# Reordering of attention start-up, first layer-norm square roots and first expert-block transposes across TensorE and ScalarE

A Trainium2 kernel in raw Bass, reviewed for correctness before it was run.

## The reference

~~~python
import jax, jax.numpy as jnp
from jax import lax
import numpy as np
D_MODEL = 1024
BATCH = 1
SEQ = 256
DEPTH = 2
GRID_W = 64
CTX_LEN = 256
LN_EPS = 1e-5
D_CONV = 512
CONV_WIDTH = 31
N_Q_HEADS = 8
N_KV_HEADS = 2
HEAD_DIM = 64
WINDOW = 128
BLOCK = 128
ROPE_BASE = 10000.0
D_ATTN = N_Q_HEADS * HEAD_DIM
D_KV = N_KV_HEADS * HEAD_DIM
N_MLSTM_HEADS = 4
MLSTM_HEAD_DIM = 128
D_MLSTM = N_MLSTM_HEADS * MLSTM_HEAD_DIM
CHUNK = 64
N_GATE_COLS = 2 * 2 * N_MLSTM_HEADS
N_BRANCHES = 3
IN_SPLITS = (2 * D_CONV, D_ATTN, D_KV, D_KV, D_MLSTM, D_MLSTM, D_MLSTM, D_MLSTM, N_GATE_COLS, N_BRANCHES * D_MODEL)
D_IN = 2 * D_CONV + D_ATTN + 2 * D_KV + 4 * D_MLSTM + N_GATE_COLS + N_BRANCHES * D_MODEL
N_EXPERTS = 16
N_GROUPS = 4
EXPERTS_PER_GROUP = N_EXPERTS // N_GROUPS
TOP_K = 2
D_EXPERT = 512
kernel_name = "hybrid_conv_swa_mlstm_moe_dit"
def layer_norm(x, g, b):
    xf = x.astype(jnp.float32)
    mu = xf.mean(-1, keepdims=True)
    var = jnp.square(xf - mu).mean(-1, keepdims=True)
    y = (xf - mu) * lax.rsqrt(var + LN_EPS)
    return (y * g.astype(jnp.float32) + b.astype(jnp.float32)).astype(x.dtype)
def split_in(p):
    offs, acc = [], 0
    for s in IN_SPLITS[:-1]:
        acc += s
        offs.append(acc)
    return jnp.split(p, offs, axis=-1)
def conv_module(a_in, w, b, g, beta):
    val, gate = jnp.split(a_in, 2, axis=-1)
    u = val * jax.nn.sigmoid(gate)
    pad = CONV_WIDTH // 2
    y = lax.conv_general_dilated(u, w[:, None, :], window_strides=(1,), padding=[(pad, pad)],
                                 dimension_numbers=("NWC", "WIO", "NWC"), feature_group_count=D_CONV) + b
    return jax.nn.silu(layer_norm(y, g, b * 0 + beta) if False else layer_norm(y, g, beta))
def rope_half(u, pos):
    nf = u.shape[-1] // 2
    inv = ROPE_BASE ** (-jnp.arange(nf, dtype=jnp.float32) / nf)
    ang = pos.astype(jnp.float32)[:, None] * inv[None, :]
    cos = jnp.cos(ang)[None, :, None, :]
    sin = jnp.sin(ang)[None, :, None, :]
    u1 = u[..., :nf].astype(jnp.float32)
    u2 = u[..., nf:].astype(jnp.float32)
    return jnp.concatenate([u1 * cos - u2 * sin, u1 * sin + u2 * cos], axis=-1).astype(u.dtype)
def axial_rope(t, row_pos, col_pos):
    half = t.shape[-1] // 2
    return jnp.concatenate([rope_half(t[..., :half], row_pos), rope_half(t[..., half:], col_pos)], axis=-1)
def sink_softmax(scores, sink):
    m = sink
    for s in scores:
        m = jnp.maximum(m, s.max(-1, keepdims=True))
    ex = [jnp.exp(s - m) for s in scores]
    denom = jnp.exp(sink - m)
    for e in ex:
        denom = denom + e.sum(-1, keepdims=True)
    return [e / denom for e in ex]
def banded_attention(q, k, v, kc, vc, sink):
    B, S, H, Dh = q.shape
    G = H // N_KV_HEADS
    nb = S // BLOCK
    scale = Dh ** -0.5
    qb = q.reshape(B, nb, BLOCK, N_KV_HEADS, G, Dh)
    def band(t):
        tb = t.reshape(B, nb, BLOCK, N_KV_HEADS, Dh)
        tp = jnp.pad(tb, ((0, 0), (1, 1), (0, 0), (0, 0), (0, 0)))
        return jnp.concatenate([tp[:, :-2], tp[:, 1:-1], tp[:, 2:]], axis=2)
    kb, vb = band(k), band(v)
    s_loc = jnp.einsum("bnqhgd,bnkhd->bnhgqk", qb, kb).astype(jnp.float32) * scale
    blk = jnp.arange(nb)[:, None]
    qpos = blk * BLOCK + jnp.arange(BLOCK)[None, :]
    kpos = blk * BLOCK - BLOCK + jnp.arange(3 * BLOCK)[None, :]
    valid = ((jnp.abs(qpos[:, :, None] - kpos[:, None, :]) <= WINDOW)
             & (kpos[:, None, :] >= 0) & (kpos[:, None, :] < S))
    s_loc = jnp.where(valid[None, :, None, None], s_loc, -jnp.inf)
    s_ctx = jnp.einsum("bnqhgd,blhd->bnhgql", qb, kc).astype(jnp.float32) * scale
    sink_l = jnp.broadcast_to(sink.astype(jnp.float32).reshape(1, 1, N_KV_HEADS, G, 1, 1), s_loc.shape[:-1] + (1,))
    p_loc, p_ctx = sink_softmax([s_loc, s_ctx], sink_l)
    o = (jnp.einsum("bnhgqk,bnkhd->bnqhgd", p_loc.astype(v.dtype), vb)
         + jnp.einsum("bnhgql,blhd->bnqhgd", p_ctx.astype(vc.dtype), vc))
    return o.reshape(B, S, H * Dh)
def context_attention(qc, kc, vc, sink):
    B, L, H, Dh = qc.shape
    G = H // N_KV_HEADS
    qg = qc.reshape(B, L, N_KV_HEADS, G, Dh)
    s = jnp.einsum("bqhgd,bkhd->bhgqk", qg, kc).astype(jnp.float32) * (Dh ** -0.5)
    sink_l = jnp.broadcast_to(sink.astype(jnp.float32).reshape(1, N_KV_HEADS, G, 1, 1), s.shape[:-1] + (1,))
    (p,) = sink_softmax([s], sink_l)
    o = jnp.einsum("bhgqk,bkhd->bqhgd", p.astype(vc.dtype), vc)
    return o.reshape(B, L, H * Dh)
def mlstm_scan(q, k, v, ig, lf, state):
    B, T, H, dh = q.shape
    nc = T // CHUNK
    tril = jnp.tril(jnp.ones((CHUNK, CHUNK), dtype=bool))
    def to_chunks(t):
        return jnp.moveaxis(t.reshape((B, nc, CHUNK) + t.shape[2:]), 1, 0)
    def step(carry, inp):
        C, n, m = carry
        qc, kc, vc, igc, lfc = inp
        b = jnp.cumsum(lfc, axis=1)
        log_d = b[:, :, None, :] - b[:, None, :, :] + igc[:, None, :, :]
        log_d = jnp.where(tril[None, :, :, None], log_d, -jnp.inf)
        inter = b + m[:, None, :]
        m_out = jnp.maximum(inter, log_d.max(axis=2))
        w_intra = jnp.exp(log_d - m_out[:, :, None, :])
        w_inter = jnp.exp(inter - m_out)
        qk = jnp.einsum("bjhd,bshd->bjsh", qc, kc) * w_intra
        num = jnp.einsum("bjsh,bshe->bjhe", qk, vc) + w_inter[..., None] * jnp.einsum("bjhd,bhde->bjhe", qc, C)
        den = qk.sum(axis=2) + w_inter * jnp.einsum("bjhd,bhd->bjh", qc, n)
        h = num / jnp.maximum(jnp.abs(den), jnp.exp(-m_out))[..., None]
        b_last = b[:, -1, :]
        log_w = b_last[:, None, :] - b + igc
        m_new = jnp.maximum(b_last + m, log_w.max(axis=1))
        w_s = jnp.exp(log_w - m_new[:, None, :])
        decay = jnp.exp(b_last + m - m_new)
        C_new = decay[..., None, None] * C + jnp.einsum("bsh,bshd,bshe->bhde", w_s, kc, vc)
        n_new = decay[..., None] * n + jnp.einsum("bsh,bshd->bhd", w_s, kc)
        return (C_new, n_new, m_new), h
    xs = (to_chunks(q), to_chunks(k), to_chunks(v), to_chunks(ig), to_chunks(lf))
    state, h = lax.scan(step, state, xs)
    h = jnp.moveaxis(h, 0, 1).reshape(B, T, H, dh)
    return h, state
def mlstm_bidir(q, k, v, gates, init_fwd, init_bwd):
    ig_f, lf_f = gates[:, :, 0, 0], jax.nn.log_sigmoid(gates[:, :, 0, 1])
    ig_b, lf_b = gates[:, :, 1, 0], jax.nn.log_sigmoid(gates[:, :, 1, 1])
    h_f, st_f = mlstm_scan(q, k, v, ig_f, lf_f, init_fwd)
    fl = lambda t: jnp.flip(t, axis=1)
    h_b, st_b = mlstm_scan(fl(q), fl(k), fl(v), fl(ig_b), fl(lf_b), init_bwd)
    return h_f + fl(h_b), st_f, st_b
def head_norm(h, g):
    mu = h.mean(-1, keepdims=True)
    var = jnp.square(h - mu).mean(-1, keepdims=True)
    y = (h - mu) * lax.rsqrt(var + LN_EPS)
    return y.reshape(h.shape[:2] + (-1,)) * g.astype(jnp.float32)
def token_mixer(u, uc, row_pos, col_pos, w_in, conv_w, conv_b, conv_ln_g, conv_ln_b, w_a_out, attn_sink,
                w_b_out, mlstm_gate_b, mlstm_norm_g, w_c_out, w_out, need_ctx_out):
    B, S, _ = u.shape
    L = uc.shape[1]
    a_in, q, k, v, mq, mk, mv, mo, mg, bg = split_in(u @ w_in)
    a_in_c, q_c, k_c, v_c, mq_c, mk_c, mv_c, mo_c, mg_c, bg_c = split_in(uc @ w_in)
    qh = axial_rope(q.reshape(B, S, N_Q_HEADS, HEAD_DIM), row_pos, col_pos)
    kh = axial_rope(k.reshape(B, S, N_KV_HEADS, HEAD_DIM), row_pos, col_pos)
    vh = v.reshape(B, S, N_KV_HEADS, HEAD_DIM)
    kch = k_c.reshape(B, L, N_KV_HEADS, HEAD_DIM)
    vch = v_c.reshape(B, L, N_KV_HEADS, HEAD_DIM)
    y_b = banded_attention(qh, kh, vh, kch, vch, attn_sink)
    def heads(t, T):
        return t.reshape(B, T, N_MLSTM_HEADS, MLSTM_HEAD_DIM).astype(jnp.float32)
    k_scale = MLSTM_HEAD_DIM ** -0.5
    gb = mlstm_gate_b.astype(jnp.float32)
    g_lat = mg.astype(jnp.float32).reshape(B, S, 2, 2, N_MLSTM_HEADS) + gb
    g_ctx = mg_c.astype(jnp.float32).reshape(B, L, 2, 2, N_MLSTM_HEADS) + gb
    zero = (jnp.zeros((B, N_MLSTM_HEADS, MLSTM_HEAD_DIM, MLSTM_HEAD_DIM), jnp.float32),
            jnp.zeros((B, N_MLSTM_HEADS, MLSTM_HEAD_DIM), jnp.float32),
            jnp.zeros((B, N_MLSTM_HEADS), jnp.float32))
    h_ctx, st_f, st_b = mlstm_bidir(heads(mq_c, L), heads(mk_c, L) * k_scale, heads(mv_c, L), g_ctx, zero, zero)
    h_lat, _, _ = mlstm_bidir(heads(mq, S), heads(mk, S) * k_scale, heads(mv, S), g_lat, st_f, st_b)
    y_c = (jax.nn.sigmoid(mo.astype(jnp.float32)) * head_norm(h_lat, mlstm_norm_g)).astype(u.dtype)
    def merge(ya, yb, yc, gates):
        ga, gbr, gc = jnp.split(jax.nn.sigmoid(gates), N_BRANCHES, axis=-1)
        return (ga * (ya @ w_a_out) + gbr * (yb @ w_b_out) + gc * (yc @ w_c_out)) @ w_out
    y_a = conv_module(a_in, conv_w, conv_b, conv_ln_g, conv_ln_b)
    y = merge(y_a, y_b, y_c, bg)
    if need_ctx_out:
        y_a_c = conv_module(a_in_c, conv_w, conv_b, conv_ln_g, conv_ln_b)
        y_b_c = context_attention(q_c.reshape(B, L, N_Q_HEADS, HEAD_DIM), kch, vch, attn_sink)
        y_c_c = (jax.nn.sigmoid(mo_c.astype(jnp.float32)) * head_norm(h_ctx, mlstm_norm_g)).astype(uc.dtype)
        y_ctx = merge(y_a_c, y_b_c, y_c_c, bg_c)
    else:
        y_ctx = None
    return y, y_ctx
def grouped_moe(t, w_router, b_router, w_gu, w_dn):
    N, D = t.shape
    scores = jax.nn.sigmoid((t @ w_router).astype(jnp.float32))
    sel = (scores + b_router.astype(jnp.float32)).reshape(N, N_GROUPS, EXPERTS_PER_GROUP)
    group_score = lax.top_k(sel, TOP_K)[0].sum(-1)
    g_idx = jnp.argmax(group_score, axis=-1)
    idx = jnp.broadcast_to(g_idx[:, None, None], (N, 1, EXPERTS_PER_GROUP))
    in_group = jnp.take_along_axis(sel, idx, axis=1)[:, 0]
    _, loc = lax.top_k(in_group, TOP_K)
    e_idx = g_idx[:, None] * EXPERTS_PER_GROUP + loc
    w = jnp.take_along_axis(scores, e_idx, axis=1)
    w = w / w.sum(-1, keepdims=True)
    gates = jnp.sum(jax.nn.one_hot(e_idx, N_EXPERTS, dtype=jnp.float32) * w[..., None], axis=1)
    out = jnp.zeros((N, D), jnp.float32)
    for e in range(N_EXPERTS):
        g_, u_ = jnp.split(t @ w_gu[e], 2, axis=-1)
        out = out + gates[:, e:e + 1] * ((jax.nn.silu(g_) * u_) @ w_dn[e]).astype(jnp.float32)
    return out.astype(t.dtype)
def setup_inputs(seed: int = 0) -> dict:
    key = jax.random.key(seed)
    ks = iter(jax.random.split(key, 40))
    f32 = jnp.float32
    def nrm(shape, scale):
        return jax.random.normal(next(ks), shape, f32) * scale
    D = D_MODEL
    beta = (8.0 * DEPTH) ** -0.25
    f_bias = jnp.linspace(3.0, 6.0, N_MLSTM_HEADS, dtype=f32)
    ig_b = nrm((DEPTH, 2, N_MLSTM_HEADS), 0.1)
    fg_b = f_bias + nrm((DEPTH, 2, N_MLSTM_HEADS), 0.1)
    return {
        "x": nrm((BATCH, SEQ, D), 1.0),
        "c": nrm((BATCH, D), 1.0),
        "ctx": nrm((BATCH, CTX_LEN, D), 1.0),
        "c_ctx": nrm((D,), 1.0),
        "ln_in_g": 1.0 + nrm((D,), 0.02),
        "ln_in_b": nrm((D,), 0.02),
        "w_router": nrm((D, N_EXPERTS), D ** -0.5),
        "b_router": nrm((N_EXPERTS,), 0.01),
        "w_mod": nrm((DEPTH, D, 6 * D), D ** -0.5),
        "b_mod": nrm((DEPTH, 6 * D), 0.02),
        "w_in": nrm((DEPTH, D, D_IN), D ** -0.5),
        "conv_w": nrm((DEPTH, CONV_WIDTH, D_CONV), CONV_WIDTH ** -0.5),
        "conv_b": nrm((DEPTH, D_CONV), 0.02),
        "conv_ln_g": 1.0 + nrm((DEPTH, D_CONV), 0.02),
        "conv_ln_b": nrm((DEPTH, D_CONV), 0.02),
        "w_a_out": nrm((DEPTH, D_CONV, D), D_CONV ** -0.5),
        "attn_sink": nrm((DEPTH, N_Q_HEADS), 0.5),
        "w_b_out": nrm((DEPTH, D_ATTN, D), D_ATTN ** -0.5),
        "mlstm_gate_b": jnp.stack([ig_b, fg_b], axis=2),
        "mlstm_norm_g": 1.0 + nrm((DEPTH, D_MLSTM), 0.02),
        "w_c_out": nrm((DEPTH, D_MLSTM, D), D_MLSTM ** -0.5),
        "w_out": nrm((DEPTH, D, D), beta * D ** -0.5),
        "ln1_g": 1.0 + nrm((DEPTH, D), 0.02),
        "ln1_b": nrm((DEPTH, D), 0.02),
        "moe_w_gu": nrm((DEPTH, N_EXPERTS, D, 2 * D_EXPERT), D ** -0.5),
        "moe_w_dn": nrm((DEPTH, N_EXPERTS, D_EXPERT, D), beta * D_EXPERT ** -0.5),
        "ln2_g": 1.0 + nrm((DEPTH, D), 0.02),
        "ln2_b": nrm((DEPTH, D), 0.02),
    }
def reference(x, c, ctx, c_ctx, ln_in_g, ln_in_b, w_router, b_router, w_mod, b_mod, w_in, conv_w, conv_b,
              conv_ln_g, conv_ln_b, w_a_out, attn_sink, w_b_out, mlstm_gate_b, mlstm_norm_g, w_c_out, w_out,
              ln1_g, ln1_b, moe_w_gu, moe_w_dn, ln2_g, ln2_b):
    B, S, D = x.shape
    L = ctx.shape[1]
    alpha = (2.0 * DEPTH) ** 0.25
    rows = S // GRID_W
    row_pos = jnp.repeat(jnp.arange(rows), GRID_W)
    col_pos = jnp.arange(rows * GRID_W) % GRID_W
    h = layer_norm(x, ln_in_g, ln_in_b)
    hc = layer_norm(ctx, ln_in_g, ln_in_b)
    silu_c = jax.nn.silu(c)
    silu_cc = jax.nn.silu(c_ctx)
    for l in range(DEPTH):
        need_ctx = l < DEPTH - 1
        sh1, sc1, g1, sh2, sc2, g2 = [t[:, None, :] for t in jnp.split(silu_c @ w_mod[l] + b_mod[l], 6, axis=-1)]
        csh1, csc1, cg1, csh2, csc2, cg2 = jnp.split(silu_cc @ w_mod[l] + b_mod[l], 6, axis=-1)
        u = h * (1 + sc1) + sh1
        uc = hc * (1 + csc1) + csh1
        y, y_ctx = token_mixer(u, uc, row_pos, col_pos, w_in[l], conv_w[l], conv_b[l], conv_ln_g[l], conv_ln_b[l],
                               w_a_out[l], attn_sink[l], w_b_out[l], mlstm_gate_b[l], mlstm_norm_g[l], w_c_out[l],
                               w_out[l], need_ctx)
        h = layer_norm(alpha * h + g1 * y, ln1_g[l], ln1_b[l])
        u2 = h * (1 + sc2) + sh2
        if need_ctx:
            hc = layer_norm(alpha * hc + cg1 * y_ctx, ln1_g[l], ln1_b[l])
            uc2 = hc * (1 + csc2) + csh2
            tokens = jnp.concatenate([u2.reshape(B * S, D), uc2.reshape(B * L, D)], axis=0)
            f = grouped_moe(tokens, w_router, b_router, moe_w_gu[l], moe_w_dn[l])
            f_lat = f[:B * S].reshape(B, S, D)
            f_ctx = f[B * S:].reshape(B, L, D)
            hc = layer_norm(alpha * hc + cg2 * f_ctx, ln2_g[l], ln2_b[l])
        else:
            f_lat = grouped_moe(u2.reshape(B * S, D), w_router, b_router, moe_w_gu[l], moe_w_dn[l]).reshape(B, S, D)
        h = layer_norm(alpha * h + g2 * f_lat, ln2_g[l], ln2_b[l])
    return h
_drawn_inputs = setup_inputs
def setup_inputs(seed=0):
    import zlib
    import numpy as np
    out = dict(_drawn_inputs(seed))
    spreads = {}
    factors = {'conv_b': 6.042,
     'conv_ln_g': 7.382,
     'conv_ln_b': 8.0,
     'attn_sink': 22.82,
     'mlstm_norm_g': 7.351}
    for name, (base, spread) in spreads.items():
        noise = np.random.default_rng([zlib.crc32(name.encode()), seed]).standard_normal(out[name].shape)
        drawn = base * np.exp(spread * noise) if base else spread * noise
        out[name] = __import__('jax').numpy.asarray(drawn.astype(out[name].dtype))
    for name, factor in factors.items():
        out[name] = (out[name] * factor).astype(out[name].dtype)
    return out
~~~

## The kernel before

This version passed the check below.

Parts that the change does not touch are left out, as marked.

~~~python
from contextlib import ExitStack
import numpy as np
import concourse.bass as bass
from concourse import mybir
F32 = mybir.dt.float32
ALU = mybir.AluOpType
ACT = mybir.ActivationFunctionType
AX_X = mybir.AxisListType.X
P = 128
D = 1024
KD = D // P
DEPTH = 2
S_LAT, S_CTX = 256, 256
T = S_LAT + S_CTX
TT = T // P
D_CONV, TAPS = 512, 31
PAD = TAPS // 2
CT = D_CONV // P
NQ, NKV, DH = 8, 2, 64
NH, MH = 4, 128
WINDOW, GRID_W, ROPE_BASE = 128, 64, 10000.0
NE, NG, EPG, DE, TOP_K = 16, 4, 4, 512, 2
FT = DE // P
EPS = 1e-5
ALPHA = (2.0 * DEPTH) ** 0.25
A_SCALE = DH ** -0.5
K_SCALE = MH ** -0.5
NEG = -1e30
NS = 6
SLOT = KD * 256
BANKS = 8
CAP = P
C_A, C_Q, C_K, C_V = 0, 1024, 1536, 1664
C_MQ, C_MK, C_MV, C_MO, C_MG, C_BG = 1792, 2304, 2816, 3328, 3840, 3856
SH1, SC1, G1, SH2, SC2, G2 = 0, 8, 16, 24, 32, 40
N_MOD = 6 * KD
UNITS = [(h, d) for h in range(NH) for d in range(2)]
def token_tiles(layer):
    return TT if layer < DEPTH - 1 else S_LAT // P
def attention_units(layer):
    return [(qt, h) for qt in range(token_tiles(layer)) for h in range(NQ)]
def key_range(qt):
    return (0, T) if qt < S_LAT // P else (S_LAT, T)
MOD_FIRST = 8
PREP_STEP = 4
def later_modulation(layer):
    if layer:
        return []
    return [(0, n) for n in range(MOD_FIRST, N_MOD // 2)] + [(1, n) for n in range(N_MOD // 2)]
def first_modulation():
    return [(0, n) for n in range(MOD_FIRST)]
def modulation_step(slots, s):
    before = slots[s - 1:s] if s else []
# ... lines 54 to 78 left out
NORM_TILES = [TT] + [token_tiles(l) for l in range(DEPTH) for which in range(2)]
def norm_halves(w):
    return sum(NORM_TILES[:w]) // 2
def on_scalar(which, h, k, tiles):
    if tiles == 2:
        return k % 2 == 1
    return h == 0 or (which == 0 and k % 2 == 1)
def psum_order():
    order = [("c",)]
    for s in range(MOD_FIRST + 1):
        order += [("prep",)] if s == PREP_STEP else []
        order += modulation_step(first_modulation(), s)
    for l in range(DEPTH):
        nt = token_tiles(l)
        later = later_modulation(l)
        order += [("tr1", l, h, k) for h in range(TT // 2) for k in range(KD // 2)]
        for j in range(CT):
            order += [("val", l, j), ("gate", l, j)]
        order += [("v", l), ("ig", l)]
        order += [("qk", l, t) for t in (4, 5, 0, 1, 2, 3)]
        order += [("perm", l, t) for t in range(6)]
        order += [("mqk", l, t) for t in range(8)]
        order += [("mv", l, c, h) for c in range(2) for h in range(TT // 2)]
        order += [("mean", l)]
        order += [("mo", l, 0, h) for h in range(nt // 2)]
        order += [("var", l)]
        order += [("mo", l, 1, h) for h in range(nt // 2)]
        n = len(attention_units(l))
        for i in range(n + 3):
            order += [("S", l, i)] if i < n else []
            order += [("PT", l, i - 2)] if 0 <= i - 2 < n else []
            order += [("PV", l, i - 3)] if 0 <= i - 3 < n else []
            order += modulation_step(later, i) if i < n else []
        order += [("yb_rows", l, t) for t in range(nt)]
        order += [("cols", l)]
        n_first, n = n, len(UNITS)
        for i in range(n + 2):
            order += [("bm", l, i)] if i < n else []
            order += [("hv", l, i - 2, t) for t in range(nt // 2)] if 0 <= i - 2 < n else []
            order += [("st", l, i - 1, s) for s in range(TT)] if 0 <= i - 1 < n else []
            order += modulation_step(later, n_first + i)
        order += [("bga", l, 0), ("bgb", l, 0), ("bgc", l, 0)]
        order += [("yc", l, h) for h in range(NH)]
        for j in range(KD):
            order += [(b, l, j) for b in ("bga", "bgb", "bgc")] if j else []
            order += [(b, l, j) for b in ("ya", "yb", "yc_")]
        order += [("g1", l, c) for c in range(nt)]
        order += [("out", l, c, h) for h in range(nt // 2) for c in range(4)]
        for h in range(nt // 2):
            order += [("tr2", l, h, k) for k in range(KD // 2)]
            order += [("router", l, h)]
            order += [("scores", l)] if h == nt // 2 - 1 else []
            order += [("nat", l, t, c) for t in (2 * h, 2 * h + 1) for c in range(2)]
        order += [("g2", l, c) for c in range(nt)]
        order += [("count", l)]
    return order, {key: (n % BANKS, n // BANKS) for n, key in enumerate(order)}
def host_constants():
    nf = DH // 4
    inv = ROPE_BASE ** (-np.arange(nf, dtype=np.float32) / np.float32(nf))
    pos = np.arange(S_LAT)
    row, col = pos // GRID_W, pos % GRID_W
    d = np.arange(P) % DH
    ang = np.where((d < DH // 2)[:, None], row[None, :], col[None, :]).astype(np.float32) * inv[d % nf][:, None]
    second = (d % (2 * nf)) >= nf
    cos, sin = np.cos(ang), np.where(second[:, None], np.sin(ang), -np.sin(ang))
# ... lines 144 to 161 left out
def build(nc, a, out):
    order, place = psum_order()
    with ExitStack() as ctx:
        def sb(name, shape):
            return ctx.enter_context(nc.sbuf_tensor(name, shape, F32))
        H = sb("H", [P, TT, D])
# ... lines 168 to 171 left out
        convT = sb("convT", [P, CT, T])
        qkT = sb("qkT", [P, 6, T])
        v_tok = sb("v_tok", [P, TT, NKV * DH])
        mqk = sb("mqk", [P, 8, T])
        mv_tok = sb("mv_tok", [P, TT, NH, MH + 1])
# ... lines 177 to 229 left out
        slot_id = ctx.enter_context(nc.sbuf_tensor("slot_id", [P, 2, TT], mybir.dt.uint32))
        expert_id = ctx.enter_context(nc.sbuf_tensor("expert_id", [1, 24], mybir.dt.int32))
        n_blocks = [blocks(l) for l in range(DEPTH)]
        xs = nc.dram_tensor("xs", [(n_blocks[0] + 2) * CAP, D], F32).ap()
        ys = nc.dram_tensor("ys", [n_blocks[0] * CAP, D], F32).ap()
# ... lines 235 to 266 left out
        psum = [ctx.enter_context(nc.psum_tensor(f"psum{b}", [P, 512], F32)) for b in range(BANKS)]
        def sem(name):
            return ctx.enter_context(nc.semaphore(name))
# ... lines 270 to 296 left out
        ROLE = {"x0": 0, "x1": 1, "g": 2, "h": 3, "u": 4, "d0": 5, "d1": 6}
# ... lines 298 to 513 left out
        SETUP, SMALL, FIRST_SMALL = 16 * len(setup), 16 * len(small), 16 * len(first_small)
# ... lines 515 to 594 left out
        def _(pe):
            def mm(dst, lhsT, rhs, start=True, stop=True):
                return nc.tensor.matmul(dst, lhsT, rhs, start=start, stop=stop)
            def done(ins, *key):
                ins.then_inc(ready_of(*key), 1)
            pe.wait_ge(c_rows_loaded, FIRST_SMALL)
# ... lines 601 to 615 left out
            for l in range(DEPTH):
                nt = token_tiles(l)
                n = nt * P
                def modulation(slots, s):
                    if 1 <= s <= len(slots):
                        x = slots[s - 1]
# ... lines 622 to 627 left out
                    if s < len(slots):
# ... lines 629 to 632 left out
                        for k in range(KD):
                            q = 32 * (k % 4)
                            last = mm(bank("mod", *x)[q:q + 32, 0:256], cT[:, k, :], w[:, k, :], k < 4, k >= 4)
                        done(last, "mod", *x)
                if l == 0:
                    pe.wait_ge(c_ready, 1)
                    for s in range(MOD_FIRST + 1):
                        if s == PREP_STEP:
                            small_rows_to_columns()
                        modulation(first_modulation(), s)
                later = later_modulation(l)
                def transposes(which, h):
                    pe.wait_ge(h_ready, 2 * (norm_halves(2 * l + which) + h + 1))
                    for k in range(KD // 2):
                        key = ("tr2" if which else "tr1", l, h, k)
                        wait_bank(pe, *key)
                        for i in range(4):
                            t, c = 2 * h + i % 2, 2 * k + i // 2
                            last = nc.tensor.transpose(bank(*key)[:, i * P:(i + 1) * P], H[:, t, c * P:(c + 1) * P],
                                                       ident[:, :])
                        done(last, *key)
                for h in range(TT // 2):
                    transposes(0, h)
# ... lines 656 to 658 left out
                def by_channel(w, cols, width, *key):
                    wait_bank(pe, *key)
                    for k in range(KD):
                        last = mm(bank(*key)[:, 0:width], w[:, k, cols:cols + P], uT[:, k, 0:width], k == 0, k == KD - 1)
                    done(last, *key)
                for j in range(CT):
                    wait_slot(pe, "a", l, j)
# ... lines 666 to 671 left out
                for t in range(TT):
                    for k in range(KD):
                        last = mm(bank("v", l)[:, t * P:(t + 1) * P], uT[:, k, t * P:(t + 1) * P], w[:, k, 0:P],
                                  k == 0, k == KD - 1)
                done(last, "v", l)
                pe.wait_ge(setup_loaded, SETUP)
                pe.wait_ge(wgate_loaded, 64 * (l + 1))
# ... lines 679 to 687 left out
                for t in range(6):
                    wait_drained(pe, "qk", l, t)
                    wait_bank(pe, "perm", l, t)
                    done(mm(bank("perm", l, t)[:, 0:S_LAT], perm[:, :], qkT[:, t, 0:S_LAT]), "perm", l, t)
                for c in range(4):
                    wait_slot(pe, "mqk", l, c)
                    for g in range(2):
                        by_channel(slot8(slot_of("mqk", l, c)), g * P, n if c < 2 else T, "mqk", l, 2 * c + g)
                def by_token(kind, c, tiles):
                    wait_slot(pe, kind, l, c)
                    w = slot8(slot_of(kind, l, c))
                    for h in range(tiles // 2):
                        wait_bank(pe, kind, l, c, h)
                        for t in (2 * h, 2 * h + 1):
                            for k in range(KD):
                                last = mm(bank(kind, l, c, h)[:, (t % 2) * 256:(t % 2 + 1) * 256],
                                          uT[:, k, t * P:(t + 1) * P], w[:, k, :], k == 0, k == KD - 1)
                        done(last, kind, l, c, h)
                def conv_norm(key, src):
                    wait_bank(pe, key, l)
                    for j in range(CT):
                        last = mm(bank(key, l)[:, 0:n], ones_mean[:, :], src[:, j, 0:n], j == 0, j == CT - 1)
                    done(last, key, l)
                by_token("mv", 0, TT)
                by_token("mv", 1, TT)
                pe.wait_ge(conv_ready, l + 1)
                conv_norm("mean", convT)
                by_token("mo", 0, nt)
                pe.wait_ge(sq_ready, l + 1)
                conv_norm("var", sq)
                by_token("mo", 1, nt)
                units = attention_units(l)
                pe.wait_ge(rope_ready, 6 * (l + 1))
                for i in range(len(units) + 3):
                    if i < len(units):
                        qt, h = units[i]
                        k0, k1 = key_range(qt)
                        r = slice(DH * (h % 2), DH * (h % 2) + DH)
                        wait_bank(pe, "S", l, i)
                        done(mm(bank("S", l, i)[:, k0:k1], qkT[r, h // 2, qt * P:(qt + 1) * P],
                                qkT[r, 4 + h // 4, k0:k1]), "S", l, i)
                    if 0 <= i - 2 < len(units):
                        m = i - 2
                        k0, k1 = key_range(units[m][0])
                        pe.wait_ge(p_ready, n_att[l] + m + 1)
                        wait_bank(pe, "PT", l, m)
                        for kt in range(k0 // P, k1 // P):
                            last = nc.tensor.transpose(bank("PT", l, m)[:, kt * P:(kt + 1) * P],
                                                       s_buf[:, m % 3, kt * P:(kt + 1) * P], ident[:, :])
                        done(last, "PT", l, m)
                    if 0 <= i - 3 < len(units):
                        m = i - 3
                        qt, h = units[m]
                        k0, k1 = key_range(qt)
                        if m == 0:
                            wait_drained(pe, "v", l)
                        wait_drained(pe, "PT", l, m)
                        wait_bank(pe, "PV", l, m)
                        g = h // 4
                        for kt in range(k0 // P, k1 // P):
                            last = mm(bank("PV", l, m)[:, 0:DH], s_buf[:, 3 + m % 2, kt * P:(kt + 1) * P],
                                      v_tok[:, kt, g * DH:(g + 1) * DH], kt == k0 // P, kt == k1 // P - 1)
                        done(last, "PV", l, m)
                    if i < len(units):
                        modulation(later, i)
                for t in range(nt):
                    wait_bank(pe, "yb_rows", l, t)
                    wait_drained(pe, "PV", l, NQ * (t + 1) - 1)
                    for c in range(4):
                        last = nc.tensor.transpose(bank("yb_rows", l, t)[:, c * P:(c + 1) * P],
                                                   convT[:, t, c * P:(c + 1) * P], ident[:, :])
                    done(last, "yb_rows", l, t)
                pe.wait_ge(gate_em, l + 1)
                wait_bank(pe, "cols", l)
                for i in range(8):
                    src = grow[0:64, 5 if i < 4 else 6, (i % 4) * P:(i % 4 + 1) * P]
                    last = nc.tensor.transpose(bank("cols", l)[:, i * 64:(i + 1) * 64], src, ident[0:64, 0:64])
                done(last, "cols", l)
                for t in range(8):
                    wait_drained(pe, "mqk", l, t)
# ... lines 768 to 770 left out
                for i in range(len(UNITS) + 2):
                    if i < len(UNITS):
                        h, d = UNITS[i]
                        wait_bank(pe, "bm", l, i)
                        done(mm(bank("bm", l, i)[:, 0:n],
                                ident[0:64, 32 * d + h:32 * d + h + 1].broadcast_to([64, P]),
                                negM_tok[:, 0:n]), "bm", l, i)
                    if 0 <= i - 2 < len(UNITS):
# ... lines 779 to 781 left out
                        for half in range(nt // 2):
                            wait_bank(pe, "hv", l, m, half)
                            for t in (2 * half, 2 * half + 1):
                                tiles = scan_tiles(t, d)
                                for s in tiles:
                                    o = (t % 2) * (MH + 1)
                                    last = mm(bank("hv", l, m, half)[:, o:o + MH + 1],
                                              w_buf[:, 4 * (m % 2) + s, t * P:(t + 1) * P],
                                              mv_tok[:, s, h, :], s == tiles[0], s == tiles[-1])
                            done(last, "hv", l, m, half)
                    if 0 <= i - 1 < len(UNITS):
                        h, d = UNITS[i - 1]
                        for s in range(TT):
                            wait_bank(pe, "st", l, i - 1, s)
                            done(mm(bank("st", l, i - 1, s)[:, 0:n], mqk[:, NH + h, s * P:(s + 1) * P],
                                    mqk[:, h, 0:n]), "st", l, i - 1, s)
                    modulation(later, len(units) + i)
                def branch_gates(j):
                    for b in ("bga", "bgb", "bgc"):
# ... lines 801 to 805 left out
                for h in range(NH):
                    wait_bank(pe, "yc", l, h)
                    for t in range(nt):
                        last = nc.tensor.transpose(bank("yc", l, h)[:, t * P:(t + 1) * P], hacc[:, t, h, :], ident[:, :])
                    done(last, "yc", l, h)
                pe.wait_ge(ya_ready, CT * (l + 1))
                for t in range(nt):
# ... lines 813 to 854 left out
                for h in range(nt // 2):
# ... lines 856 to 860 left out
                    for k in range(KD):
                        q = 32 * (k % 4)
                        last = mm(bank(*key)[q:q + 32, 0:256], wrouter[:, k, :], uT[:, k, h * 256:(h + 1) * 256],
                                  k < 4, k >= 4)
                    done(last, *key)
                    if h == nt // 2 - 1:
                        for x in range(nt // 2):
                            wait_drained(pe, "router", l, x)
                        wait_bank(pe, "scores", l)
                        for t in range(nt):
                            last = mm(bank("scores", l)[:, t * NE:(t + 1) * NE], router_rows[:, t * P:(t + 1) * P],
                                      select[:, :])
                        done(last, "scores", l)
                    for t in (2 * h, 2 * h + 1):
                        for c in range(2):
                            wait_bank(pe, "nat", l, t, c)
                            for k in range(4):
                                last = nc.tensor.transpose(bank("nat", l, t, c)[:, k * P:(k + 1) * P],
                                                           uT[:, 4 * c + k, t * P:(t + 1) * P], ident[:, :])
                            done(last, "nat", l, t, c)
                gate_rows(1, G2)
                pe.wait_ge(picked, l + 1)
                wait_bank(pe, "count", l)
                b = bank("count", l)
                for t in range(nt + 1):
                    for x in range(min(t + 1, nt)):
                        last = mm(b[:, t * NE:(t + 1) * NE], before[:, :] if x == t else ones_mean[:, :],
                                  r_rank[:, x, :], x == 0, x == min(t, nt - 1))
                done(last, "count", l)
                uses = {}
                for key in order[:order.index(("count", l)) + 1]:
# ... lines 892 to 894 left out
                def role_wait(role, count):
                    if not (isinstance(count, int) and count == 0):
                        pe.wait_ge(blk_drained[role], count)
                def x_transposes(b, u, nth):
                    pe.wait_ge(x_blk_loaded[u], nth * 16 + 16 * (loads_before(l, u) + 1))
                    for r, k0 in (("x0", 0), ("x1", 4)):
                        role_wait(r, b + xblk_base[l])
                        for k in range(4):
                            last = nc.tensor.transpose(psum[ROLE[r]][:, k * P:(k + 1) * P],
                                                       x_blk[:, u, (k0 + k) * P:(k0 + k + 1) * P], ident[:, :])
                        last.then_inc(blk_ready[r], 1)
                def up(b, u, role, first, i):
                    for half in range(2):
# ... lines 908 to 911 left out
                        for k in range(4):
                            last = mm(psum[ROLE[role]][:, :], xT_blk[:, u, 4 * half + k, :], slot4(m % NS)[:, k, :],
                                      half == 0 and k == 0, half == 1 and k == 3)
                    last.then_inc(blk_ready[role], 1)
                def hidden(b, u):
                    pe.wait_ge(blk_drained["u"], b + (blk_base[l] + 1))
                    role_wait("h", b + blk_base[l])
                    for k in range(FT):
                        last = nc.tensor.transpose(psum[ROLE["h"]][:, k * P:(k + 1) * P],
                                                   hid_blk[:, u, k * P:(k + 1) * P], ident[:, :])
                    last.then_inc(blk_ready["h"], 1)
                def down(b, u, first, i):
                    pe.wait_ge(blk_drained["h"], b + (blk_base[l] + 1))
                    for half in range(2):
                        m = index[("moe", l, first, f"d{half}")]
                        pe.wait_ge(loaded[m % NS], i * 64 + 32 * (m // NS + 1))
                        role = f"d{half}"
                        role_wait(role, b + blk_base[l])
                        for k in range(FT):
                            last = mm(psum[ROLE[role]][:, :], hT_blk[:, u, k * P:(k + 1) * P], slot4(m % NS)[:, k, :],
                                      k == 0, k == FT - 1)
                        last.then_inc(blk_ready[role], 1)
                def block_products(b, first, i):
                    u = first % 2
                    x_transposes(b + 1, 1 - u, i + (first + 1) // 2)
                    for r in ("x0", "x1"):
                        pe.wait_ge(blk_drained[r], b + (xblk_base[l] + 1))
                    up(b, u, "g", first, i)
                    if first > 0:
                        hidden(b - 1, 1 - u)
                    up(b, u, "u", first, i)
                    if first > 0:
                        down(b - 1, 1 - u, first, i)
                nb = n_blocks[l]
                x_transposes(0, 0, 0)
                block_products(0, 0, 0)
                with pe.Fori(0, (nb - 1) // 2) as i:
                    for first in (1, 2):
                        block_products(i * 2 + first, first, i)
                hidden(nb - 1, (nb - 1) % 2)
                down(nb - 1, (nb - 1) % 2, nb, 0)
                for r in ROLE:
                    pe.wait_ge(blk_drained[r], xblk_base[l] + nb + 1 if r[0] == "x" else blk_base[l] + nb)
        @block.scalar
        def _(act):
            chain = [0]
            def link(ins):
                chain[0] += 1
                ins.then_inc(act_chain, 1)
                act.wait_ge(act_chain, chain[0])
            f = nc.scalar.activation
            for dst, src in first_small:
                act.dma_start(dst, src).then_inc(c_rows_loaded, 16)
            for dst, src in small:
                act.dma_start(dst, src).then_inc(rows_loaded, 16)
            wait_drained(act, "c")
            f(cT[:, :, 0:2], cT[:, :, 0:2], ACT.Silu).then_inc(c_ready, 1)
            def norm_std(w, h):
                act.wait_ge(ln_var, norm_halves(w) + h + 1)
                f(sd[:, 2 * h:2 * h + 2], mv[:, 2 * h:2 * h + 2, 1], ACT.Sqrt, bias=eps[:, :]).then_inc(ln_std, 1)
            act.wait_ge(consts_set, 1)
            for h in range(TT // 2):
                norm_std(0, h)
            for l in range(DEPTH):
                nt = token_tiles(l)
                n = nt * P
                later = later_modulation(l)
                def modulation(slots, s):
                    if s < len(slots):
                        x = slots[s]
                        wait_ready(act, "mod", *x)
                        if s >= 2:
                            wait_ready(act, "modt", *slots[s - 2])
                        f(mod_rows[:, x[1] % 2, :], bank("mod", *x)[:, 0:256], ACT.Copy)\
                            .then_inc(drained_of("mod", *x), 1)
                if l == 0:
                    for s in range(MOD_FIRST):
                        modulation(first_modulation(), s)
                def modulate(which, h, k):
                    key = ("tr2" if which else "tr1", l, h, k)
                    if not on_scalar(which, h, k, nt if which else TT):
                        return
                    wait_ready(act, *key)
                    for c in range(2):
                        x = 2 * k + c
                        last = f(uT[:, x, h * 256:(h + 1) * 256], bank(*key)[:, c * 256:(c + 1) * 256], ACT.Identity,
                                 bias=fold[:, 2 * l + which, 1, x, h:h + 1], scale=fold[:, 2 * l + which, 0, x, h:h + 1])
                    last.then_inc(drained_of(*key), 1)
                def norm_and_modulate(which, after_first):
                    w = 2 * l + which
                    if w:
                        norm_std(w, 0)
                    act.wait_ge(folded, w + 1)
                    for h in range((nt if which else TT) // 2):
                        for k in range(KD // 2):
                            if (h, k) == (0, 2) and w and NORM_TILES[w] > 2:
                                norm_std(w, 1)
                            modulate(which, h, k)
                        if which:
                            after_first(h)
                norm_and_modulate(0, None)
# ... lines 1013 to 1020 left out
                for t in (4, 5, 0, 1, 2, 3):
                    w = T if t >= 4 else n
                    wait_ready(act, "qk", l, t)
                    f(qkT[:, t, 0:w], bank("qk", l, t)[:, 0:w], ACT.Copy).then_inc(drained_of("qk", l, t), 1)
                for t in range(6):
                    wait_ready(act, "perm", l, t)
# ... lines 1027 to 1040 left out
                def output_gates(c):
                    for h in range(nt // 2):
                        key = ("mo", l, c, h)
                        wait_ready(act, *key)
                        f(mo_tok[:, 2 * h:2 * h + 2, 2 * c:2 * c + 2, :],
                          bank(*key)[:, :].rearrange("p (t g d) -> p t g d", t=2, g=2), ACT.Sigmoid)\
                            .then_inc(drained_of(*key), 1)
                values(0)
                act.wait_ge(gate_x, l + 1)
                link(f(grow[0:64, 2, :], grow[0:64, 1, :], ACT.Exp))
                f(grow[0:64, 3, :], grow[0:64, 2, :], ACT.Ln, bias=1.0).then_inc(gate_l, 1)
                values(1)
                act.wait_ge(gate_m, l + 1)
                f(grow[0:64, 6, :], grow[0:64, 4, :], ACT.Exp, scale=-1.0).then_inc(gate_em, 1)
                wait_drained(act, "mean", l)
                f(sq[:, :, 0:n], convT[:, :, 0:n], ACT.Square).then_inc(sq_ready, 1)
                act.wait_ge(rows_used, 2 * l + 1)
                output_gates(0)
                for u in range(2):
                    act.wait_ge(y_stored[u], 16)
                wait_ready(act, "var", l)
                f(yab[:, 0, 0:n], bank("var", l)[:, 0:n], ACT.Sqrt, bias=eps[:, :]).then_inc(drained_of("var", l), 1)
                act.wait_ge(scaled_ready, l + 1)
                for j in range(CT):
                    f(yab[:, j, 0:n], convT[:, j, 0:n], ACT.Silu, bias=smallT[:, l, N_MOD + 8 + j:N_MOD + 9 + j],
                      scale=smallT[:, l, N_MOD + 4 + j:N_MOD + 5 + j]).then_inc(ya_ready, 1)
                output_gates(1)
                units = attention_units(l)
                modulation(later, 0)
                for i in range(len(units) + 2):
                    if i < len(units):
                        qt, h = units[i]
                        k0, k1 = key_range(qt)
                        act.wait_ge(s_ready, n_att[l] + i + 1)
                        f(s_buf[:, i % 3, k0:k1], s_buf[:, i % 3, k0:k1], ACT.Exp, bias=a_max[:, i % 3, 1:2],
                          accum_out=a_sum[:, i % 3, 0:1])
                        f(a_sum[:, i % 3, 1:2], sink[:, l, h:h + 1], ACT.Exp, bias=a_max[:, i % 3, 1:2])\
                            .then_inc(p_exp, 1)
                    if 0 <= i - 2 < len(units):
                        m = i - 2
                        k0, k1 = key_range(units[m][0])
                        wait_ready(act, "PT", l, m)
                        if m >= 2:
                            wait_ready(act, "PV", l, m - 2)
                        f(s_buf[:, 3 + m % 2, k0:k1], bank("PT", l, m)[:, k0:k1], ACT.Copy)\
                            .then_inc(drained_of("PT", l, m), 1)
                    if 0 < i < len(units):
                        modulation(later, i)
                for t in range(nt):
                    wait_ready(act, "yb_rows", l, t)
                    f(yab[:, 4:8, t * P:(t + 1) * P], bank("yb_rows", l, t)[:, :].rearrange("p (c q) -> p c q", c=4),
                      ACT.Copy).then_inc(drained_of("yb_rows", l, t), 1)
                for i in range(len(UNITS)):
                    h, d = UNITS[i]
                    r = 32 * d + h
                    act.wait_ge(tri_ready, len(UNITS) * l + i + 1)
                    if i >= 2:
                        wait_ready(act, "hv", l, i - 2, nt // 2 - 1)
                    for s in range(TT):
                        if s < nt:
                            last = f(w_buf[:, 4 * (i % 2) + s, s * P:(s + 1) * P], tri_buf[:, i % 2, s, :], ACT.Exp)
                        for t0, t1 in scan_ranges(s, d, n):
                            last = f(w_buf[:, 4 * (i % 2) + s, t0:t1], bank("bm", l, i)[:, t0:t1], ACT.Exp,
                                     bias=gate_cols[:, s, r:r + 1])
                    last.then_inc(drained_of("bm", l, i), 1)
                    modulation(later, len(units) + i)
                act.wait_ge(hc_ready, l + 1)
                f(hsq[:, 0:nt], hacc[:, 0:nt], ACT.Square).then_inc(hsq_ready, 1)
                act.wait_ge(hvar, l + 1)
                f(hstat[:, 2, 0:NH * nt], hstat[:, 1, 0:NH * nt], ACT.Sqrt, bias=eps[:, :], scale=1.0 / MH)\
                    .then_inc(hstd, 1)
                for h in range(NH):
# ... lines 1113 to 1127 left out
                def rows_and_scores(h):
# ... lines 1129 to 1131 left out
                    if h == nt // 2 - 1:
                        wait_ready(act, "scores", l)
                        f(r_sc[:, 0:nt, :], bank("scores", l)[:, 0:nt * NE].rearrange("p (t e) -> p t e", t=nt),
                          ACT.Sigmoid).then_inc(drained_of("scores", l), 1)
                    for t in (2 * h, 2 * h + 1):
                        for c in range(2):
# ... lines 1138 to 1174 left out
        def _(dve):
# ... lines 1176 to 1252 left out
            for l in range(DEPTH):
                nt = token_tiles(l)
                n = nt * P
                streams = nt // 2
                def modulation(slots, s):
                    if 1 <= s <= len(slots):
                        m, x = slots[s - 1]
# ... lines 1260 to 1268 left out
                if l == 0:
                    wait_modulation(first_modulation())
                    fold_norm(0)
                def modulate(which):
# ... lines 1273 to 1314 left out
                for t in range(6):
# ... lines 1316 to 1318 left out
                    link(v.tensor_tensor(qkT[:, t, 0:S_LAT], qkT[:, t, 0:S_LAT], rope[:, 0, :], ALU.mult))
                    v.tensor_tensor(qkT[:, t, 0:S_LAT], qkT[:, t, 0:S_LAT], partner, ALU.add).then_inc(rope_ready, 1)
                dve.wait_ge(rope_ready, 6 * (l + 1))
                link(v.tensor_copy(grow[0:64, 0, :], grow[64:128, 7, :]))
# ... lines 1323 to 1359 left out
                for i in range(len(units) + 3):
                    if i < len(units):
# ... lines 1362 to 1375 left out
                        v.tensor_scalar(a_max[:, b, 1:2], a_max[:, b, 0:1], sink[:, l, h:h + 1], -1.0,
                                        ALU.max, ALU.mult).then_inc(s_ready, 1)
                    if 0 <= i - 1 < len(units):
                        m = i - 1
                        b = m % 3
                        k0, k1 = key_range(units[m][0])
                        dve.wait_ge(p_exp, n_att[l] + m + 1)
                        link(v.tensor_tensor(a_sum[:, b, 2:3], a_sum[:, b, 0:1], a_sum[:, b, 1:2], ALU.add))
                        v.reciprocal(a_rden[:, m % 4, :], a_sum[:, b, 2:3]).then_inc(p_ready, 1)
                    if 0 <= i - 3 < len(units):
                        m = i - 3
                        qt, h = units[m]
                        wait_ready(dve, "PV", l, m)
                        dve.wait_ge(p_ready, n_att[l] + m + 1)
                        if m == 0:
                            dve.wait_ge(ya_ready, CT * (l + 1))
# ... lines 1392 to 1463 left out
                link(v.tensor_tensor(hv, hv, gain.unsqueeze(1).broadcast_to([P, nt, NH, MH]), ALU.mult))
                wait_drained(dve, "mo", l, 0, nt // 2 - 1)
                wait_drained(dve, "mo", l, 1, nt // 2 - 1)
                v.tensor_tensor(hv, hv, mo_tok[:, 0:nt], ALU.mult).then_inc(hn_ready, 1)
                for j in range(KD):
# ... lines 1469 to 1496 left out
                modulate(1)
                wait_drained(dve, "scores", l)
                rs = r_sel[:, 0:nt, :].rearrange("p t (g e) -> p t g e", g=NG)
                rk = r_rank[:, 0:nt, :].rearrange("p t (g e) -> p t g e", g=NG)
# ... lines 1501 to 1608 left out
INPUTS = ["x", "c", "ctx", "c_ctx", "ln_in_g", "ln_in_b", "w_router", "b_router", "w_mod", "b_mod", "w_in", "conv_w",
          "conv_b", "conv_ln_g", "conv_ln_b", "w_a_out", "attn_sink", "w_b_out", "mlstm_gate_b", "mlstm_norm_g",
          "w_c_out", "w_out", "ln1_g", "ln1_b", "moe_w_gu", "moe_w_dn", "ln2_g", "ln2_b"]
def kernel(**inputs):
# ... lines 1613 to 1618 left out
    for name, value in host.items():
        arrays[f"in_{name}"] = value
        aps[name] = nc.dram_tensor(f"in_{name}", value.shape, mybir.dt.from_np(value.dtype), kind="ExternalInput").ap()
    out = nc.dram_tensor("out", (1, S_LAT, D), F32, kind="ExternalOutput").ap()
# ... lines 1623 to 1626 left out
~~~

## The change

The change fills idle time at three phase boundaries without adding any work. The first two attention score products, and their exponentials, move ahead of the second half of the mLSTM output-gate projection, so that the softmax chain is already running while that projection is computed. The second half of the first layer norm's square root is issued after the first modulation copy. In the expert phase, the transposes of block 1 are issued after block 0's gate product instead of before it. `psum_order()` is edited to match the new order, so bank numbers and semaphore counts follow from it.

~~~diff
--- before.py
+++ after.py
@@ -101,12 +101,13 @@
         order += [("mv", l, c, h) for c in range(2) for h in range(TT // 2)]
         order += [("mean", l)]
         order += [("mo", l, 0, h) for h in range(nt // 2)]
         order += [("var", l)]
+        order += [("S", l, 0), ("S", l, 1)]
         order += [("mo", l, 1, h) for h in range(nt // 2)]
         n = len(attention_units(l))
         for i in range(n + 3):
-            order += [("S", l, i)] if i < n else []
+            order += [("S", l, i)] if 2 <= i < n else []
             order += [("PT", l, i - 2)] if 0 <= i - 2 < n else []
             order += [("PV", l, i - 3)] if 0 <= i - 3 < n else []
             order += modulation_step(later, i) if i < n else []
         order += [("yb_rows", l, t) for t in range(nt)]
@@ -714,19 +715,23 @@
                 conv_norm("mean", convT)
                 by_token("mo", 0, nt)
                 pe.wait_ge(sq_ready, l + 1)
                 conv_norm("var", sq)
-                by_token("mo", 1, nt)
                 units = attention_units(l)
                 pe.wait_ge(rope_ready, 6 * (l + 1))
+                def scores(i):
+                    qt, h = units[i]
+                    k0, k1 = key_range(qt)
+                    r = slice(DH * (h % 2), DH * (h % 2) + DH)
+                    wait_bank(pe, "S", l, i)
+                    done(mm(bank("S", l, i)[:, k0:k1], qkT[r, h // 2, qt * P:(qt + 1) * P],
+                            qkT[r, 4 + h // 4, k0:k1]), "S", l, i)
+                scores(0)
+                scores(1)
+                by_token("mo", 1, nt)
                 for i in range(len(units) + 3):
-                    if i < len(units):
-                        qt, h = units[i]
-                        k0, k1 = key_range(qt)
-                        r = slice(DH * (h % 2), DH * (h % 2) + DH)
-                        wait_bank(pe, "S", l, i)
-                        done(mm(bank("S", l, i)[:, k0:k1], qkT[r, h // 2, qt * P:(qt + 1) * P],
-                                qkT[r, 4 + h // 4, k0:k1]), "S", l, i)
+                    if 2 <= i < len(units):
+                        scores(i)
                     if 0 <= i - 2 < len(units):
                         m = i - 2
                         k0, k1 = key_range(units[m][0])
                         pe.wait_ge(p_ready, n_att[l] + m + 1)
@@ -932,12 +937,15 @@
                                       k == 0, k == FT - 1)
                         last.then_inc(blk_ready[role], 1)
                 def block_products(b, first, i):
                     u = first % 2
-                    x_transposes(b + 1, 1 - u, i + (first + 1) // 2)
+                    if first > 0:
+                        x_transposes(b + 1, 1 - u, i + (first + 1) // 2)
                     for r in ("x0", "x1"):
                         pe.wait_ge(blk_drained[r], b + (xblk_base[l] + 1))
                     up(b, u, "g", first, i)
+                    if first == 0:
+                        x_transposes(1, 1, 0)
                     if first > 0:
                         hidden(b - 1, 1 - u)
                     up(b, u, "u", first, i)
                     if first > 0:
@@ -969,10 +977,9 @@
             def norm_std(w, h):
                 act.wait_ge(ln_var, norm_halves(w) + h + 1)
                 f(sd[:, 2 * h:2 * h + 2], mv[:, 2 * h:2 * h + 2, 1], ACT.Sqrt, bias=eps[:, :]).then_inc(ln_std, 1)
             act.wait_ge(consts_set, 1)
-            for h in range(TT // 2):
-                norm_std(0, h)
+            norm_std(0, 0)
             for l in range(DEPTH):
                 nt = token_tiles(l)
                 n = nt * P
                 later = later_modulation(l)
@@ -984,9 +991,11 @@
                             wait_ready(act, "modt", *slots[s - 2])
                         f(mod_rows[:, x[1] % 2, :], bank("mod", *x)[:, 0:256], ACT.Copy)\
                             .then_inc(drained_of("mod", *x), 1)
                 if l == 0:
-                    for s in range(MOD_FIRST):
+                    modulation(first_modulation(), 0)
+                    norm_std(0, 1)
+                    for s in range(1, MOD_FIRST):
                         modulation(first_modulation(), s)
                 def modulate(which, h, k):
                     key = ("tr2" if which else "tr1", l, h, k)
                     if not on_scalar(which, h, k, nt if which else TT):
@@ -1063,20 +1072,24 @@
                 act.wait_ge(scaled_ready, l + 1)
                 for j in range(CT):
                     f(yab[:, j, 0:n], convT[:, j, 0:n], ACT.Silu, bias=smallT[:, l, N_MOD + 8 + j:N_MOD + 9 + j],
                       scale=smallT[:, l, N_MOD + 4 + j:N_MOD + 5 + j]).then_inc(ya_ready, 1)
+                units = attention_units(l)
+                def probs(i):
+                    qt, h = units[i]
+                    k0, k1 = key_range(qt)
+                    act.wait_ge(s_ready, n_att[l] + i + 1)
+                    f(s_buf[:, i % 3, k0:k1], s_buf[:, i % 3, k0:k1], ACT.Exp, bias=a_max[:, i % 3, 1:2],
+                      accum_out=a_sum[:, i % 3, 0:1])
+                    f(a_sum[:, i % 3, 1:2], sink[:, l, h:h + 1], ACT.Exp, bias=a_max[:, i % 3, 1:2])\
+                        .then_inc(p_exp, 1)
+                probs(0)
+                probs(1)
                 output_gates(1)
-                units = attention_units(l)
                 modulation(later, 0)
                 for i in range(len(units) + 2):
-                    if i < len(units):
-                        qt, h = units[i]
-                        k0, k1 = key_range(qt)
-                        act.wait_ge(s_ready, n_att[l] + i + 1)
-                        f(s_buf[:, i % 3, k0:k1], s_buf[:, i % 3, k0:k1], ACT.Exp, bias=a_max[:, i % 3, 1:2],
-                          accum_out=a_sum[:, i % 3, 0:1])
-                        f(a_sum[:, i % 3, 1:2], sink[:, l, h:h + 1], ACT.Exp, bias=a_max[:, i % 3, 1:2])\
-                            .then_inc(p_exp, 1)
+                    if 2 <= i < len(units):
+                        probs(i)
                     if 0 <= i - 2 < len(units):
                         m = i - 2
                         k0, k1 = key_range(units[m][0])
                         wait_ready(act, "PT", l, m)
~~~

## The check

The check is the build for the chip, then a run in the instruction-level simulator with its race detector on. The run must end, and the outputs must be finite and agree with the reference within bounds. The ways it can end:

A. it passes
B. a data race: two accesses to the same memory (SBUF, PSUM or DRAM) that nothing orders, a PSUM bank conflict among them
C. a semaphore race: a wait that different increments can meet, or an increment or clear that is not ordered with a wait and can change what the wait sees
D. deadlock or hang: instructions wait on each other for ever, whether the build finds the cycle, the simulator stops, or the run times out
E. NaN or inf turns up in an output or on the way
F. wrong values: finite, but they differ from the reference by more than the check allows
G. a read of memory that was never written or still holds another tile's data, or an access out of bounds
H. the build refuses the kernel: no space, an operand or instruction that the hardware rules do not allow, or a check of the builder such as low-precision accumulation
I. the chip stops the program with an error

## The review, before the run

**PSUM order against TensorE's program.** The new list reads `var`, `S0`, `S1`, `mo(1,·)`, then the loop with `if 2 <= i < n`. TensorE issues `conv_norm("var", sq)`, `scores(0)`, `scores(1)`, `by_token("mo", 1, nt)`, then `if 2 <= i < len(units): scores(i)`. The two agree. No key is lost or doubled, so within each layer every key from `S2` onward keeps its bank and round.

**Bank reuse, layer 0 (nt=4).** Number `S0` as 0.
- The earlier users at distance eight are: `S0`←`mv00`, `S1`←`mv01`, `mo10`←`mv10`, `mo11`←`mv11`, `mod0`←`mean`, `modt0`←`mo00`, `mod1`←`mo01`, `S2`←`var`.
- Next come `PT0`←`S0`, `modt1`←`S1`, `mod2`←`mo10`, `S3`←`mo11`.
- Layer 1 has one fewer `mo` per half and no modulation: `S0`←`mqk7`, `S1`←`mv00`, `mo10`←`mv01`, `S2`←`mv10`, `PT0`←`mv11`.

Each is guarded by `wait_bank`. The Trainium skill's PSUM page says two engines in one bank and quadrant raise a collision; the drain wait before each reuse excludes that.

**Deadlock at the attention start.** This deserves the closest trace, because ScalarE now blocks on `s_ready` before it drains `mo(1,·)`.
- `probs(0)` and `probs(1)` need `n_att[l]+1` and `+2` from VectorE, which needs only `S0` and `S1`. TensorE issues both before `mo1`.
- VectorE at i=1 finishes `S1` and its `s_ready` before waiting for `p_exp` 1, which `probs(0)` gives. Any wait for `modt0` follows from there.
- `modt0` needs the `mod0` drain, which follows `output_gates(1)` on ScalarE. That needs `mo1`, whose banks were freed by `mv` drains.
- `PT0` needs `p_ready` 1, already given. `S3` needs `mo11` drained, which ScalarE does before `probs(2)`.

No cycle appears.

**Operands of the early scores.** `pe.wait_ge(rope_ready, 6 * (l + 1))` still precedes `scores(0)`. VectorE finishes rope before the gate and convolution-norm work that leads to `sq_ready`, so this wait closes no cycle.

**Shared buffers.**
- `s_buf`, `a_max` and `a_sum` keep their `% 3` rotation, and ScalarE's order of units is unchanged.
- VectorE still writes attention output into `convT` only after `dve.wait_ge(ya_ready, CT * (l + 1))`.
- `sq` is read by the `var` product, which still precedes `S0` on TensorE.
- `mo_tok` is written later than before. Its reader waits explicitly on `wait_drained(dve, "mo", l, 1, nt // 2 - 1)`.
- `uT` stays live past attention for later products, so an overlap between it and `s_buf` is not plausible.

**First norm.** `norm_std(0, 1)` now follows one modulation copy. That copy needs TensorE's `mod` slot 0, which needs `c_ready`, weights and a fresh bank. None of these waits on the second `ln_std`. The counts 1 and 2 on `ln_var` and `ln_std` are unchanged. `modt0` depends only on the copy ahead of the moved square root.

**Expert block 0.** The old call with `first=0`, `i=0` gave arguments `(1, 1, 0)`; the new call is `x_transposes(1, 1, 0)`. Block 0's `up` reads `xT_blk[:, 0]` and writes bank 2. The transposes use banks 0 and 1 after `role_wait` for `1 + xblk_base[l]`. The earlier wait for block 0's drains has the same value. A drain engine expecting x(1) before g(0) still progresses, since TensorE waits for no g(0) drain in between. The loop body for `first` 1 and 2 is unchanged, and so are the final counts.

**Python scope.** `scores` and `probs` close over `l` and `units`, defined before use. The PT and PV branches recompute `k0`, `k1`, `qt` and `h`. No new operand shapes or numerics arise.

**Least trusted place.** The reload of `x_blk[:, 1]` is not visible. If its loader took `blk_ready["g"]` as proof that x(1) had been transposed, block 0 would now break that. The dedicated `x0`/`x1` semaphores make this unlikely. Hidden aliasing of `s_buf` is the second doubt.

Chances: A 90%, B 4%, C 1%, D 3%, E 0.3%, F 0.7%, G 0.5%, H 0.4%, I 0.1%.
Forecast: A.

## The result

The version passed the check.

## Which parts matter

Each of these was run through the same check:

- the change without its part at lines 718 to 936 (from `by_token("mo", 1, nt)`) of the kernel before: failed with a data race ("PsumBankConflict: PSUM bank conflict (core 0): PE WRITE(psum0) and the earlier Activation READ(psum0) both use PSUM bank 0, partitions 0-31, and nothing orders them: the earlier instruction is Activation instruction #347 and engine PE is only synchronized with Activation instructions through #346. Two engines may not access one 2048-byte PSUM bank within the same 32-partition quadrant at the same time, reads included and whether or not their bytes overlap (here partitions 0-127 on Activation and 0-127 on PE): the bank is one single-ported RAM per partiti")
- the change without its part at lines 988 to 1078 (from `for s in range(MOD_FIRST):`) of the kernel before: deadlocked ("DeadlockException: Deadlock detected! / simulate(): machine quiescent with 45 timeline(s) still parked — deadlock: /   core 0 I-1466: parked on SemWait { wait: SyncWait { sync_type: semaphore, id: 102, ant_name: Some("psum_ready2"), wait_mode: sem_ge_imm, wait_value: Some(5), wait_reg: None }, receive_overhead_ns: 8 }")

## Why

**Attention start.** In layer 0, counting `psum_order()` with one `mod` and one `modt` entry per modulation slot, `var` is entry 63. `S0`, `S1` and the two `mo` entries of the second half are 64 to 67. They sit in banks 0, 1, 2 and 3, whose previous users are the four `mv` entries 56 to 59. Each reuse passes `wait_bank`, whose body is left out.

Against the version before, the edit in layer 0 permutes entries 64 to 68 (`mod` slot 0 moves from 67 to 68), so banks 0 to 4 get other users in that round; from entry 69 on every key of layer 0 keeps its bank and round. The list matches TensorE's new order, so what could have broken is the waiting across engines. In code order:
- TensorE issues `scores(0)`, `scores(1)`, then `by_token("mo", 1, nt)`.
- ScalarE runs `probs(0)`, `probs(1)`, then `output_gates(1)`, then `modulation(later, 0)`.

`probs` waits for `s_ready`, which needs the two score products, both issued earlier, and VectorE to reach its attention loop through lines that are partly left out. `output_gates(1)` waits for products that need none of ScalarE's later work. So the printed code shows no cycle, and the run ended. `pe.wait_ge(rope_ready, 6 * (l + 1))` still stands before the first score.

**First norm.** The second root follows one modulation copy. That copy needs `mod` slot 0, hence `c_ready`, and the `Silu` that gives it comes before `norm_std(0, 0)` on ScalarE.

The run without lines 988 to 1078 deadlocked. By its line range it keeps the shortened `norm_std(0, 0)` at lines 973 to 974 but loses the inserted `norm_std(0, 1)`, so the second root is never issued there. TensorE's `transposes(0, h)` waits at h=1 for `h_ready` 4, and only later reaches the `v` product. By the same count, the fifth use of bank 2 is entry 34, `("v", 0)`. This matches the printed wait of `psum_ready2` for 5, if ready counts are round plus one. Whoever is parked there waits for a product that stands in TensorE's code after the transposes it cannot pass. The parked engine and VectorE's wait on `ln_std` are not shown. This stop lies before attention, so the run does not judge the moved `probs`.

**Expert block 0.** The change is a pair: `if first > 0:` suppresses the old call, and `if first == 0: x_transposes(1, 1, 0)` issues it after `up(b, u, "g", first, i)`.

The run without lines 718 to 936 raced on `psum0`, which in the expert phase is role `x0`; the message does not name the phase. By its line range it restores the unconditional call at line 936 and keeps the inserted one after line 939. Block 1's transposes are then issued twice. Both issues wait for the same value, `1 + xblk_base[l]`, which the drain of block 0 already meets. The second write to bank 0 is thus unordered with ScalarE's read of the first. That fits the message that TensorE is synchronized "only … through #346" while the reader is #347.

In the passing version the transposes of block 1 are issued once, so that wait is enough. The next block waits for `b + (xblk_base[l] + 1)`, which is 2 plus the base at b=1.

**What is not settled.** The contents of the two parts are read from their line ranges. The run without lines 718 to 936 also restored TensorE's old score order. By the bank count and the printed waits, that restoration alone should neither race nor deadlock; it was not run alone. Leaving out only the `probs` move, or only the edit of `psum_order()`, was not run. The reload of `x_blk` and the drain code of the expert phase are left out above.

## On a chip

The Trainium skill's page "PSUM — Partial Sum Buffer" says the chip neither arbitrates nor stalls on two engines in one bank and quadrant, so on silicon these orders rest on the same semaphores the detector followed. Whether the moves save any time is shown by nothing above.

## The review in hindsight

The forecast was right. The step that decided it was placing both engines' programs side by side at the attention start: "`mo1`, whose banks were freed by `mv` drains", together with `probs(0)` and `probs(1)` needing only products that TensorE has already issued.

Two places can be filled in. For block 0 the review says "The earlier wait for block 0's drains has the same value", which is right for the one issue that the change makes. The same value also means that a second issue would not be held back. The review checked the arguments of the moved call, but did not say that the guard and the insertion must stand together, which is what the race appears to show.

"an overlap between it and `s_buf` is not plausible" is an opinion that no quoted line closes; the pass found no fault there.

## What to carry to other kernels

When a call is moved, count its issues on every path: the guard that removes the old one and the line that adds the new one are one edit. If both remain, a wait for a count that is already met lets the second write through, and if neither remains, the increment is missing and engines that wait for it park. When products are reordered among PSUM banks, list each bank's previous user first, then walk the waits of the other engines in code order.
